# Rescheduling of vector-engine work in the SSM/MLA projection phase and in the conv-FFN group loop, with matching tensor-engine order changes

A Trainium2 kernel in raw Bass, reviewed for correctness before it was run.

## The reference

~~~python
import math
import jax
import jax.numpy as jnp
from jax import lax
import numpy as np
D_MODEL = 2048
BATCH = 1
SEQ = 256
DEPTH = 1
CHUNK = 64
MEM_LEN = 256
MIX = D_MODEL
EPS = 1e-6
NEG = -1e30
MLA_HEADS = 6
MLA_NOPE = 128
MLA_ROPE = 64
MLA_V = 128
MLA_Q_RANK = 512
MLA_KV_RANK = 256
ROPE_THETA = 10000.0
Q_BLOCK = 128
SSM_INNER = 768
SSM_HEAD_DIM = 64
SSM_HEADS = SSM_INNER // SSM_HEAD_DIM
SSM_GROUPS = 2
SSM_STATE = 128
SSM_CONV = 4
SSM_CONV_DIM = SSM_INNER + 2 * SSM_GROUPS * SSM_STATE
SWA_HEADS = 8
SWA_KV_HEADS = 2
SWA_HEAD_DIM = 64
SWA_WINDOW = 128
SWA_WINDOW_CHUNKS = SWA_WINDOW // CHUNK
X_HEADS = 4
X_HEAD_DIM = 128
D_FF = 5632
FFN_CONV = 3
MLA_COLS = MLA_Q_RANK + MLA_KV_RANK + MLA_ROPE
SSM_COLS = SSM_INNER + SSM_CONV_DIM + SSM_HEADS
SWA_COLS = (SWA_HEADS + 2 * SWA_KV_HEADS) * SWA_HEAD_DIM
IN_COLS = MLA_COLS + SSM_COLS + SWA_COLS
OUT_COLS = MLA_HEADS * MLA_V + SSM_INNER + SWA_HEADS * SWA_HEAD_DIM
kernel_name = "hybrid_mla_ssd_swa_stream_encoder"
def rmsnorm(x, g):
    xf = x.astype(jnp.float32)
    y = xf * lax.rsqrt(jnp.mean(xf * xf, axis=-1, keepdims=True) + EPS) * g.astype(jnp.float32)
    return y.astype(x.dtype)
def causal_dwconv(x, w, b):
    k_w = w.shape[0]
    seq = x.shape[1]
    xp = jnp.pad(x, ((0, 0), (k_w - 1, 0), (0, 0)))
    return sum(xp[:, k:k + seq] * w[k] for k in range(k_w)) + b
def rope_tables(positions):
    inv = ROPE_THETA ** (-jnp.arange(0, MLA_ROPE, 2, dtype=jnp.float32) / MLA_ROPE)
    ang = positions.astype(jnp.float32)[..., None] * inv
    return jnp.cos(ang)[:, :, None, :], jnp.sin(ang)[:, :, None, :]
def apply_rope(t, cos, sin):
    t1, t2 = jnp.split(t, 2, axis=-1)
    return jnp.concatenate([t1 * cos - t2 * sin, t2 * cos + t1 * sin], axis=-1).astype(t.dtype)
def chunk_causal_attention(q, k, v, scale):
    bsz, seq, heads, dk = q.shape
    dv = v.shape[-1]
    nb = seq // Q_BLOCK
    qb = q.reshape(bsz, nb, Q_BLOCK, heads, dk).swapaxes(0, 1)
    key_chunk = jnp.arange(seq) // CHUNK
    def one_block(args):
        qblk, bi = args
        s = jnp.einsum('bqhd,bkhd->bhqk', qblk, k, preferred_element_type=jnp.float32) * scale
        q_chunk = (bi * Q_BLOCK + jnp.arange(Q_BLOCK)) // CHUNK
        mask = key_chunk[None, :] <= q_chunk[:, None]
        p = jax.nn.softmax(jnp.where(mask, s, NEG), axis=-1).astype(v.dtype)
        return jnp.einsum('bhqk,bkhd->bqhd', p, v)
    o = lax.map(one_block, (qb, jnp.arange(nb)))
    return o.swapaxes(0, 1).reshape(bsz, seq, heads, dv)
def mla_mixer(p, cos, sin, q_norm, w_uq, kv_norm, w_ukv, out_norm):
    bsz, seq, _ = p.shape
    c_q, c_kv, k_r = jnp.split(p, [MLA_Q_RANK, MLA_Q_RANK + MLA_KV_RANK], axis=-1)
    q = (rmsnorm(c_q, q_norm) @ w_uq).reshape(bsz, seq, MLA_HEADS, MLA_NOPE + MLA_ROPE)
    q = jnp.concatenate([q[..., :MLA_NOPE], apply_rope(q[..., MLA_NOPE:], cos, sin)], axis=-1)
    kv = (rmsnorm(c_kv, kv_norm) @ w_ukv).reshape(bsz, seq, MLA_HEADS, MLA_NOPE + MLA_V)
    k_rope = apply_rope(k_r.reshape(bsz, seq, 1, MLA_ROPE), cos, sin)
    k = jnp.concatenate([kv[..., :MLA_NOPE],
                         jnp.broadcast_to(k_rope, (bsz, seq, MLA_HEADS, MLA_ROPE)).astype(kv.dtype)], axis=-1)
    v = kv[..., MLA_NOPE:]
    o = chunk_causal_attention(q, k, v, (MLA_NOPE + MLA_ROPE) ** -0.5)
    return rmsnorm(o.reshape(bsz, seq, MLA_HEADS * MLA_V), out_norm)
def ssd_scan(x, dt, a, b_in, c_in):
    bsz, seq, heads, hp = x.shape
    groups, n = b_in.shape[2], b_in.shape[3]
    r = heads // groups
    q = CHUNK
    nc = seq // q
    xc = x.reshape(bsz, nc, q, groups, r, hp)
    dtc = dt.reshape(bsz, nc, q, groups, r)
    ac = dtc * a.reshape(groups, r)
    bc = b_in.reshape(bsz, nc, q, groups, n)
    cc = c_in.reshape(bsz, nc, q, groups, n)
    a_cum = jnp.cumsum(ac, axis=2)
    seg = a_cum[:, :, :, None] - a_cum[:, :, None, :]
    causal = jnp.tril(jnp.ones((q, q), dtype=bool))[:, :, None, None]
    lmat = jnp.exp(jnp.where(causal, seg, -jnp.inf))
    cb = jnp.einsum('bcign,bcjgn->bcijg', cc, bc, preferred_element_type=jnp.float32)
    w = cb[..., None] * lmat * dtc[:, :, None]
    y_diag = jnp.einsum('bcijgr,bcjgrp->bcigrp', w, xc)
    decay = jnp.exp(a_cum[:, :, -1:] - a_cum)
    states = jnp.einsum('bcjgn,bcjgr,bcjgrp->bcgrpn', bc, decay * dtc, xc)
    chunk_decay = jnp.exp(a_cum[:, :, -1])
    def step(h, inp):
        s, d = inp
        return h * d[..., None, None] + s, h
    h0 = jnp.zeros((bsz, groups, r, hp, n), dtype=states.dtype)
    _, h_prev = lax.scan(step, h0, (states.swapaxes(0, 1), chunk_decay.swapaxes(0, 1)))
    h_prev = h_prev.swapaxes(0, 1)
    y_off = jnp.einsum('bcign,bcgrpn,bcigr->bcigrp', cc, h_prev, jnp.exp(a_cum))
    return (y_diag + y_off).reshape(bsz, seq, heads, hp).astype(x.dtype)
def mamba2_mixer(p, conv_w, conv_b, dt_bias, a_log, d_skip, norm_g):
    bsz, seq, _ = p.shape
    z, xbc, dt_raw = jnp.split(p, [SSM_INNER, SSM_INNER + SSM_CONV_DIM], axis=-1)
    xbc = jax.nn.silu(causal_dwconv(xbc, conv_w, conv_b))
    xs, b_in, c_in = jnp.split(xbc, [SSM_INNER, SSM_INNER + SSM_GROUPS * SSM_STATE], axis=-1)
    dt = jax.nn.softplus(dt_raw.astype(jnp.float32) + dt_bias.astype(jnp.float32))
    a = -jnp.exp(a_log.astype(jnp.float32))
    xs = xs.reshape(bsz, seq, SSM_HEADS, SSM_HEAD_DIM)
    y = ssd_scan(xs, dt, a,
                 b_in.reshape(bsz, seq, SSM_GROUPS, SSM_STATE),
                 c_in.reshape(bsz, seq, SSM_GROUPS, SSM_STATE))
    y = (y + d_skip[:, None] * xs).reshape(bsz, seq, SSM_INNER)
    return rmsnorm(y * jax.nn.silu(z), norm_g)
def swa_mixer(p, sinks, out_norm):
    bsz, seq, _ = p.shape
    nc = seq // CHUNK
    rep = SWA_HEADS // SWA_KV_HEADS
    q, k, v = jnp.split(p, [SWA_HEADS * SWA_HEAD_DIM, (SWA_HEADS + SWA_KV_HEADS) * SWA_HEAD_DIM], axis=-1)
    q = q.reshape(bsz, nc, CHUNK, SWA_KV_HEADS, rep, SWA_HEAD_DIM)
    k = k.reshape(bsz, nc, CHUNK, SWA_KV_HEADS, SWA_HEAD_DIM)
    v = v.reshape(bsz, nc, CHUNK, SWA_KV_HEADS, SWA_HEAD_DIM)
    def band(t):
        parts = [jnp.pad(t, ((0, 0), (d, 0), (0, 0), (0, 0), (0, 0)))[:, :nc]
                 for d in range(SWA_WINDOW_CHUNKS - 1, -1, -1)]
        return jnp.concatenate(parts, axis=2)
    kb, vb = band(k), band(v)
    s = jnp.einsum('bcqgrd,bckgd->bcgrqk', q, kb, preferred_element_type=jnp.float32) * SWA_HEAD_DIM ** -0.5
    dist = SWA_WINDOW_CHUNKS - 1 - jnp.arange(SWA_WINDOW_CHUNKS * CHUNK) // CHUNK
    valid = jnp.arange(nc)[:, None] >= dist[None, :]
    s = jnp.where(valid[None, :, None, None, None, :], s, NEG)
    sink = sinks.astype(jnp.float32).reshape(SWA_KV_HEADS, rep)[None, None, :, :, None, None]
    m = jnp.maximum(jnp.max(s, axis=-1, keepdims=True), sink)
    e = jnp.exp(s - m)
    pr = e / (jnp.sum(e, axis=-1, keepdims=True) + jnp.exp(sink - m))
    o = jnp.einsum('bcgrqk,bckgd->bcqgrd', pr.astype(vb.dtype), vb)
    return rmsnorm(o.reshape(bsz, seq, SWA_HEADS * SWA_HEAD_DIM), out_norm)
def cross_attention(u, m, wq, wkv, wo):
    bsz, seq, _ = u.shape
    mlen = m.shape[1]
    q = (u @ wq).reshape(bsz, seq, X_HEADS, X_HEAD_DIM)
    kv = (m @ wkv).reshape(bsz, mlen, 2, X_HEADS, X_HEAD_DIM)
    k, v = kv[:, :, 0], kv[:, :, 1]
    s = jnp.einsum('bshd,bmhd->bhsm', q, k, preferred_element_type=jnp.float32) * X_HEAD_DIM ** -0.5
    p = jax.nn.softmax(s, axis=-1).astype(v.dtype)
    o = jnp.einsum('bhsm,bmhd->bshd', p, v).reshape(bsz, seq, X_HEADS * X_HEAD_DIM)
    return o @ wo
def conv_ffn(u, w_up, conv_w, conv_b, w_down):
    hdn = causal_dwconv(u @ w_up, conv_w, conv_b)
    g, val = jnp.split(hdn, 2, axis=-1)
    return (jax.nn.silu(g) * val) @ w_down
def setup_inputs(seed: int = 0) -> dict:
    key = jax.random.key(seed)
    ks = iter(jax.random.split(key, 48))
    L = DEPTH
    def nrm(shape, scale):
        return jax.random.normal(next(ks), shape, jnp.float32) * scale
    def gain(shape):
        return 1.0 + 0.02 * jax.random.normal(next(ks), shape, jnp.float32)
    x = nrm((BATCH, SEQ, D_MODEL), 1.0)
    mem = nrm((BATCH, MEM_LEN, D_MODEL), 1.0)
    positions = jnp.broadcast_to(jnp.arange(SEQ, dtype=jnp.int32), (BATCH, SEQ))
    dt0 = jnp.exp(jax.random.uniform(next(ks), (L, SSM_HEADS), jnp.float32,
                                     minval=math.log(1e-3), maxval=math.log(1e-1)))
    ssm_dt_bias = dt0 + jnp.log(-jnp.expm1(-dt0))
    ssm_a_log = jnp.log(jax.random.uniform(next(ks), (L, SSM_HEADS), jnp.float32, minval=1.0, maxval=16.0))
    return {
        "x": x,
        "mem": mem,
        "positions": positions,
        "norm_mix": gain((L, D_MODEL)),
        "w_in": nrm((L, D_MODEL, IN_COLS), D_MODEL ** -0.5),
        "mla_q_norm": gain((L, MLA_Q_RANK)),
        "mla_w_uq": nrm((L, MLA_Q_RANK, MLA_HEADS * (MLA_NOPE + MLA_ROPE)), MLA_Q_RANK ** -0.5),
        "mla_kv_norm": gain((L, MLA_KV_RANK)),
        "mla_w_ukv": nrm((L, MLA_KV_RANK, MLA_HEADS * (MLA_NOPE + MLA_V)), MLA_KV_RANK ** -0.5),
        "mla_out_norm": gain((L, MLA_HEADS * MLA_V)),
        "ssm_conv_w": nrm((L, SSM_CONV, SSM_CONV_DIM), SSM_CONV ** -0.5),
        "ssm_conv_b": nrm((L, SSM_CONV_DIM), 0.01),
        "ssm_dt_bias": ssm_dt_bias,
        "ssm_a_log": ssm_a_log,
        "ssm_d": 1.0 + 0.1 * jax.random.normal(next(ks), (L, SSM_HEADS), jnp.float32),
        "ssm_norm": gain((L, SSM_INNER)),
        "swa_sinks": nrm((L, SWA_HEADS), 0.5),
        "swa_out_norm": gain((L, SWA_HEADS * SWA_HEAD_DIM)),
        "w_out": nrm((L, OUT_COLS, D_MODEL), OUT_COLS ** -0.5),
        "norm_cross": gain((L, D_MODEL)),
        "norm_mem": gain((L, D_MODEL)),
        "cross_wq": nrm((L, D_MODEL, X_HEADS * X_HEAD_DIM), D_MODEL ** -0.5),
        "cross_wkv": nrm((L, D_MODEL, 2 * X_HEADS * X_HEAD_DIM), D_MODEL ** -0.5),
        "cross_wo": nrm((L, X_HEADS * X_HEAD_DIM, D_MODEL), (X_HEADS * X_HEAD_DIM) ** -0.5),
        "norm_ffn": gain((L, D_MODEL)),
        "ffn_w_up": nrm((L, D_MODEL, 2 * D_FF), D_MODEL ** -0.5),
        "ffn_conv_w": nrm((L, FFN_CONV, 2 * D_FF), FFN_CONV ** -0.5),
        "ffn_conv_b": nrm((L, 2 * D_FF), 0.01),
        "ffn_w_down": nrm((L, D_FF, D_MODEL), D_FF ** -0.5),
        "norm_final": gain((D_MODEL,)),
    }
def reference(x, mem, positions, norm_mix, w_in, mla_q_norm, mla_w_uq, mla_kv_norm, mla_w_ukv,
              mla_out_norm, ssm_conv_w, ssm_conv_b, ssm_dt_bias, ssm_a_log, ssm_d, ssm_norm,
              swa_sinks, swa_out_norm, w_out, norm_cross, norm_mem, cross_wq, cross_wkv, cross_wo,
              norm_ffn, ffn_w_up, ffn_conv_w, ffn_conv_b, ffn_w_down, norm_final):
    cos, sin = rope_tables(positions)
    h = x
    for l in range(DEPTH):
        u = rmsnorm(h, norm_mix[l])
        proj = u @ w_in[l]
        p_mla, p_ssm, p_swa = jnp.split(proj, [MLA_COLS, MLA_COLS + SSM_COLS], axis=-1)
        y_a = mla_mixer(p_mla, cos, sin, mla_q_norm[l], mla_w_uq[l], mla_kv_norm[l], mla_w_ukv[l], mla_out_norm[l])
        y_b = mamba2_mixer(p_ssm, ssm_conv_w[l], ssm_conv_b[l], ssm_dt_bias[l], ssm_a_log[l], ssm_d[l], ssm_norm[l])
        y_c = swa_mixer(p_swa, swa_sinks[l], swa_out_norm[l])
        h = h + jnp.concatenate([y_a, y_b, y_c], axis=-1) @ w_out[l]
        h = h + cross_attention(rmsnorm(h, norm_cross[l]), rmsnorm(mem, norm_mem[l]),
                                cross_wq[l], cross_wkv[l], cross_wo[l])
        h = h + conv_ffn(rmsnorm(h, norm_ffn[l]), ffn_w_up[l], ffn_conv_w[l], ffn_conv_b[l], ffn_w_down[l])
    return rmsnorm(h, norm_final)
_drawn_inputs = setup_inputs
def setup_inputs(seed=0):
    import zlib
    import numpy as np
    out = dict(_drawn_inputs(seed))
    spreads = {}
    factors = {'mla_q_norm': 6.245,
     'mla_kv_norm': 4.534,
     'mla_out_norm': 5.966,
     'ssm_conv_b': 8.0,
     'ssm_norm': 6.153,
     'swa_sinks': 8.0,
     'swa_out_norm': 7.263,
     'norm_cross': 8.0,
     'norm_mem': 8.0,
     'norm_ffn': 5.06,
     'ffn_conv_b': 23.747,
     'norm_final': 7.457}
    for name, (base, spread) in spreads.items():
        noise = np.random.default_rng([zlib.crc32(name.encode()), seed]).standard_normal(out[name].shape)
        drawn = base * np.exp(spread * noise) if base else spread * noise
        out[name] = jnp.asarray(drawn.astype(out[name].dtype))
    for name, factor in factors.items():
        out[name] = (out[name] * factor).astype(out[name].dtype)
    return out
~~~

## The kernel before

This version passed the check below.

Parts that the change does not touch are left out, as marked.

~~~python
from contextlib import ExitStack
import numpy as np
import concourse.bass as bass
from concourse import mybir
F32, F32R, I32 = mybir.dt.float32, mybir.dt.float32r, mybir.dt.int32
ALU, ACT, AX = mybir.AluOpType, mybir.ActivationFunctionType, mybir.AxisListType
P = 128
T = 256
TT = T // P
D = 2048
KD = D // P
M = 256
EPS = 1e-6
NEG = -1e30
FF = 5632
FT = FF // P
RING = 3
CH = 2048
MLA_H, NOPE, ROPE, VD = 6, 128, 64, 128
SSM_H, SSM_P = 12, 64
SWA_H, SWA_D = 8, 64
X_H, X_D = 4, 128
COL_KR, COL_Z, COL_XBC, COL_DT, COL_Q = 768, 832, 1600, 2880, 2892
N_XK, N_XV, N_CQ, N_KRDT, N_XBC, N_QKV, N_ZA, N_U, N_ZB, N_OUT, N_WQ, N_WO, N_FFN = 0, 4, 8, 14, 15, 25, 31, 34, 38, 41, 57, 61, 65
GROUP = 12
GROUPS = FT // 4
LAST = N_FFN + GROUP * GROUPS
V_MIX, V_CROSS, V_FFN, V_CQ, V_CKV, V_MLA, V_SSM, V_SWA, V_CB = 0, 16, 32, 48, 52, 54, 60, 66, 70
V_ROWS_A = 80
V_CW = V_ROWS_A
V_FW = V_CW + 40
V_FB = V_FW + 3 * 2 * FT
V_MEM = V_FB + 2 * FT
V_ALL = V_MEM + 16
C_ID, C_ONE, C_MLA, C_SWA, C_CAUSAL, C_INV, C_SGN = 0, 128, 256, 640, 1024, 1408, 1409
C_ALL = 1410
A_SWA, A_MLA, A_X = 0, SWA_H, SWA_H + MLA_H
def constant_table():
# ... lines 39 to 50 left out
    c[:, C_INV] = np.tile(freq, 4)
# ... lines 52 to 55 left out
def landed(n):
    return 16 * sum(dmas_of(m) for m in range(n % RING, n + 1, RING))
def products(n):
    extra = {N_U: 3, N_U + 1: 3, N_U + 2: 6, N_U + 3: 1}
    return n + 1 + sum(v for m, v in extra.items() if m <= n)
# ... lines 61 to 63 left out
class Engine:
    def __init__(self, eng):
        self.eng, self.last = eng, None
    def mark(self, ins, signal):
        ins.then_inc(signal.sem, 1)
        signal.n = signal.n + 1
        self.last = signal
    def settle(self):
        self.eng.wait_ge(self.last.sem, self.last.n)
def encoder(nc, x, mem, positions, norm_mix, w_in, mla_q_norm, mla_w_uq, mla_kv_norm, mla_w_ukv, mla_out_norm,
# ... lines 74 to 77 left out
    with ctx:
        def sb(name, shape, dt=F32):
            return ctx.enter_context(nc.sbuf_tensor(name, shape, dt))
        signals = {}
        def S(name):
            if name not in signals:
                signals[name] = Signal(ctx.enter_context(nc.semaphore(name)))
# ... lines 85 to 96 left out
        bank = [ctx.enter_context(nc.psum_tensor(f"bank{i}", [P, 512], F32)) for i in range(8)]
# ... lines 98 to 165 left out
        def _(sp):
# ... lines 167 to 195 left out
            for k in range(3):
                sp.dma_start(vrows[0:2 * FT, 2 + k, :], ffn_conv_w[0, k].rearrange("(r c) -> r c", c=P)).then_inc(vectors, 16)
            sp.dma_start(vrows[0:2 * FT, 5, :], ffn_conv_b[0].rearrange("(r c) -> r c", c=P)).then_inc(vectors, 16)
            load(2, rows(cross_wkv)[:, :, 2 * P:3 * P], (KD, P))
            for t in range(TT):
# ... lines 201 to 208 left out
            for g in range(4):
                raw_free(N_XV + g)
                load(N_XV + g, rows(cross_wkv)[:, 4 * g:4 * g + 4, 512:1024], (4, 512))
            def load_columns(first, count, w, col):
                v = rows(w)
                with sp.Fori(0, count // RING) as i:
# ... lines 215 to 224 left out
            for lo_, hi_, col in ((0, ROPE, COL_KR), (ROPE, ROPE + SSM_H, COL_DT)):
                sp.dma_start(slot[:, :, lo_:hi_], rows(w_in)[:, :, col:col + hi_ - lo_]).then_inc(
                    S(f"raw_landed{N_KRDT % RING}").sem, 16)
            load_columns(N_XBC, 10, w_in, COL_XBC)
# ... lines 229 to 260 left out
            with sp.Fori(0, GROUPS) as i:
                for c in range(GROUP):
                    n = N_FFN + c
                    sp.wait_ge(S("lo_ready").sem, i * GROUP + (n - RING + 1))
                    if c < 8:
                        col = (c % 2) * FF + (c // 2) * P
# ... lines 267 to 275 left out
            sp.wait_ge(S("out_stored").sem, 16 * TT * 4)
        def landed_at(n, i, per):
            return landed(n) if i is None else i * (16 * per // RING) + landed(n)
        @block.scalar
        def _(act):
            a = Engine(act)
            def split(n, i=None, per=GROUP):
                act.wait_ge(S(f"raw_landed{n % RING}").sem, landed_at(n, i, per))
                if i is not None or n >= RING:
                    before = products(n - RING)
                    act.wait_ge(S("products_done").sem, before if i is None else i * per + before)
                a.mark(act.copy(hi[:, n % RING, :], raw[:, n % RING, :]), S("hi_ready"))
            def token_root(name):
                act.wait_ge(S(f"{name}_var").sem, 1)
                a.mark(act.activation(small[:, s_std:s_std + 2], small[:, s_var:s_var + 2], ACT.Sqrt), S(f"{name}_std"))
            def block_squares(name, added, cb, first):
                for t in range(TT):
                    act.wait_ge(S(added).sem, first + t)
                    if cb >= 2:
                        a.settle()
# ... lines 296 to 349 left out
            def wait_product(n):
                act.wait_ge(S("products_done").sem, products(n))
            def take(n, b, dst):
                wait_product(n)
# ... lines 354 to 377 left out
            for n in range(N_XV, N_XV + 4):
                if n > N_XV:
                    for g in (2 * (n - N_XV) - 2, 2 * (n - N_XV) - 1):
                        act.wait_ge(S("products_done").sem, products(n - 1))
                        token_hi("x", g, V_MIX, X_BANKS[g])
                split(n + 2)
# ... lines 384 to 463 left out
            def take_u(n):
# ... lines 465 to 468 left out
                for m, dst in enumerate(dsts):
                    act.wait_ge(S("products_done").sem, first + m + 1)
                    a.mark(act.copy(dst, bank[(first + m) % 3][:, 0:T]), S("tile_taken"))
            for n in range(N_ZA, N_OUT + 1):
# ... lines 473 to 492 left out
            squares("mla", o_mla, sq_mla, 6)
            act.wait_ge(S("products_done").sem, products(N_OUT - 1))
            mixer_hi("mla", o_mla, 6, uh[:, 10:16, :], V_MLA)
            for n in range(N_OUT + 1, N_OUT + 16):
                cb, step_ = (n - N_OUT - 4) // 3, (n - N_OUT - 4) % 3
                if n == N_OUT + 4:
                    act.wait_ge(S("products_done").sem, products(n - 1))
                    mixer_hi("ssm", yT, 6, ch, V_SSM)
                split(n + 2)
# ... lines 502 to 546 left out
            token_root("hf")
            def ffn_group(i, last=False):
                def at_turn(v, per):
                    return i * per + v
                def gated_hi(k):
                    act.wait_ge(S("prod_ready").sem, at_turn(k + 1 + 4, 4))
                    a.mark(act.copy(ch[:, k, :], prod[:, :]), S("gated_hi"))
                for c in range(GROUP):
# ... lines 555 to 559 left out
                    if c < 8:
                        s, v, k = c % 4, c % 2, c // 2
                        act.wait_ge(S("fconv_raw").sem, at_turn(c + 3, 8))
                        act.wait_ge(S("prod_ready").sem, at_turn(k + 3, 4))
                        tile = at_turn(v * FT + k, 4)
                        a.mark(act.activation(cacc[:, s, :], craw[:, s, :], ACT.Identity,
                                              scale=vecs[:, bass.ds(tile + (V_FW + 2 * 2 * FT), 1)],
                                              bias=vecs[:, bass.ds(tile + V_FB, 1)]), S("fconv_first"))
                        if v == 1:
                            act.wait_ge(S("fconv_done").sem, at_turn(2 * k + 1, 8))
                            a.mark(act.activation(sil[:, :], cacc[:, s - 1, :], ACT.Silu), S("silu_ready"))
                        elif k > 0:
# ... lines 572 to 583 left out
        def _(dve):
            d = Engine(dve)
            step = S("vector_step")
            def go(ins, signal=None):
                d.mark(ins, signal or step)
                d.settle()
            def split(n, i=None, per=GROUP):
                v = n + 1
                dve.wait_ge(S("hi_ready").sem, v if i is None else i * per + v)
                if i is not None or n >= RING:
                    before = products(n - RING)
                    dve.wait_ge(S("products_done").sem, before if i is None else i * per + before)
                d.mark(dve.tensor_tensor(lo[:, n % RING, :], raw[:, n % RING, :], hi[:, n % RING, :].bitcast(F32), ALU.subtract),
                       S("lo_ready"))
# ... lines 598 to 691 left out
            def take_key(n):
                dve.wait_ge(S("products_done").sem, products(n))
                d.mark(dve.tensor_tensor(kxT[:, n, :], bank[n % 3][:, 0:T], mem_scale, ALU.mult), S("key_taken"))
            dve.wait_ge(S("x_landed").sem, 32)
# ... lines 696 to 727 left out
            for n in range(N_XV, N_XV + 4):
                if n > N_XV:
                    for g in (2 * (n - N_XV) - 2, 2 * (n - N_XV) - 1):
                        dve.wait_ge(S("products_done").sem, products(n - 1))
                        token_lo("x", g, V_MIX, X_BANKS[g])
                split(n + 2)
                if n == N_XV + 2:
                    dve.wait_ge(S("sincos").sem, 1)
                    go(dve.tensor_scalar(sinT, sinT, tab[:, C_SGN:C_SGN + 1], None, ALU.mult))
            dve.wait_ge(S("products_done").sem, products(N_XV + 3))
            for g in (6, 7):
                token_lo("x", g, V_MIX, X_BANKS[g])
# ... lines 740 to 750 left out
            def conv_rest(n):
# ... lines 752 to 754 left out
                for k in (1, 2, 3):
                    col = V_CW + 10 * (3 - k) + c
                    go(dve.scalar_tensor_tensor(out=convacc[:, s, k:T], in0=convraw[:, s, 0:T - k], scalar=vecs[:, col:col + 1],
                                                in1=convacc[:, s, k:T], op0=ALU.mult, op1=ALU.add),
                       S("conv_done") if k == 3 else None)
            def rotate(tile):
                for q in range(4):
                    d.mark(dve.tensor_copy(rot[32 * q:32 * q + 32, :], tile[32 * (q ^ 1):32 * (q ^ 1) + 32, :]), step)
                d.settle()
                go(dve.tensor_tensor(rot, rot, sinT, ALU.mult))
                go(dve.tensor_tensor(tile, tile, cosT, ALU.mult))
                go(dve.tensor_tensor(tile, tile, rot, ALU.add), S("rotated"))
            H = slice(0, SSM_H)
            r0, r1, r2, r3 = (dt_rows[H, k, :] for k in range(4))
            for n in range(N_XBC, N_XBC + 10):
# ... lines 770 to 776 left out
                if n == 17:
                    dve.wait_ge(S("dt_exp").sem, 1)
                    go(dve.tensor_scalar(r3, r2, 1.0, None, ALU.add))
                    go(dve.tensor_scalar(r1, r3, -1.0, None, ALU.add), S("dt_w"))
                    go(dve.tensor_scalar(acum[H, :], r1, 0.0, None, ALU.is_equal))
                    go(dve.tensor_tensor(r1, r1, acum[H, :], ALU.add))
                    go(dve.reciprocal(r1, r1))
                if n == 19:
                    dve.wait_ge(S("dt_ln").sem, 1)
                    go(dve.tensor_tensor(r3, r3, acum[H, :], ALU.add))
                    go(dve.tensor_tensor(r3, r3, r1, ALU.mult))
                    go(dve.tensor_tensor(r3, r3, r2, ALU.mult))
                    go(dve.tensor_tensor(r0, r0, r3, ALU.add))
                if n == 20:
                    dve.wait_ge(S("a_exp").sem, 1)
                    go(dve.tensor_scalar(r1, r0, row12[:, 2:3], -1.0, ALU.mult, ALU.mult))
                    for t in range(TT):
                        go(dve.tensor_tensor_scan(acum[H, t * P:(t + 1) * P], tab[H, C_ONE:C_ONE + P], r1[:, t * P:(t + 1) * P], 0.0,
                                                  ALU.mult, ALU.add))
                    go(dve.tensor_scalar(r2, acum[H, :], -1.0, None, ALU.mult))
                    go(dve.tensor_scalar(r3[:, 0:P], r2[:, 0:P], acum[H, P - 1:P], None, ALU.add), S("dt_rows_ready"))
                if n == 21:
                    feature_var("cq", 7, rtmp_a, 512)
                    feature_var("ckv", 6, rtmp_b, 256)
                if n == 22:
                    dve.wait_ge(S("dt_turned").sem, 1)
                    go(dve.tensor_copy(small[:, s_cols:s_cols + 60], bank[6][:, 0:60]), S("dt_cols_ready"))
                if n == 23:
                    feature_scale("cq", cq_raw[:, 0:4, :], 4, rtmp_a)
                conv_rest(n)
                if n == 18:
                    dve.wait_ge(S("kr_parts").sem, 2)
                    rotate(krT)
                if n == 24:
                    feature_scale("ckv", cq_raw[:, 4:6, :], 2, rtmp_b)
            split(N_QKV + 2)
            feature_lo("cq", cq_raw, 4, ch, cl, V_CQ)
            for g in range(2):
                dve.wait_ge(S("cb_done").sem, g + 1)
                go(dve.tensor_tensor(cbm[:, g, :], bank[3 + g][:, 0:384], tab[:, C_CAUSAL:C_CAUSAL + 384], ALU.mult), S("cb_masked"))
            split(N_QKV + 3)
            feature_lo("ckv", cq_raw[:, 4:6, :], 2, ch[:, 4:6, :], cl[:, 4:6, :], V_CKV)
            def ssd_seg(h):
                na0, na1, ea0 = (small[:, s_cols + 12 * k + h:s_cols + 12 * k + h + 1] for k in (2, 3, 4))
                b, e = bank[3 + h % 2], dec[:, h % 4, :]
                dve.wait_ge(S("acum_spread").sem, h + 1)
                if h >= 4:
                    dve.wait_ge(S("ssd_used").sem, h - 3)
                d.mark(dve.tensor_scalar(e[:, 0:P], b[:, 0:P], na0, 0.0, ALU.add, ALU.min), step)
                d.mark(dve.tensor_scalar(e[:, P:T], b[:, P:T], ea0, 0.0, ALU.add, ALU.min), step)
                d.mark(dve.tensor_scalar(e[:, T:T + P], b[:, P:T], na1, 0.0, ALU.add, ALU.min), S("seg_ready"))
            def ssd_weigh(h):
                dt0, dt1 = (small[:, s_cols + 12 * k + h:s_cols + 12 * k + h + 1] for k in (0, 1))
                e, g = dec[:, h % 4, :], h // 6
                dve.wait_ge(S("decay_ready").sem, h + 1)
                d.mark(dve.scalar_tensor_tensor(out=e[:, 0:T], in0=e[:, 0:T], scalar=dt0, in1=cbm[:, g, 0:T],
                                                op0=ALU.mult, op1=ALU.mult), step)
                d.mark(dve.scalar_tensor_tensor(out=e[:, T:T + P], in0=e[:, T:T + P], scalar=dt1, in1=cbm[:, g, T:T + P],
                                                op0=ALU.mult, op1=ALU.mult), S("ssd_weights"))
            def take_y(pair):
                dve.wait_ge(S("ssd_used").sem, 2 * pair + 2)
                d.mark(dve.scalar_tensor_tensor(out=yT[:, pair, :], in0=xbcT[:, pair, :], scalar=small[:, s_dcol + pair:s_dcol + pair + 1],
                                                in1=bank[5 + pair % 2][:, 0:T], op0=ALU.mult, op1=ALU.add), S("y_taken"))
            def take_vm(t):
                dve.wait_ge(S("products_done").sem, products(N_U + 2) + t + 1)
                d.mark(dve.tensor_copy(vm[:, t, 0:512], bank[3][:, :]), S("vm_ready"))
                d.mark(dve.tensor_copy(vm[:, t, 512:768], bank[4][:, 0:256]), S("vm_ready"))
            for n in range(N_SSD, N_OUT + 1):
# ... lines 845 to 854 left out
                pair = pair_of(n)
                if pair is not None:
                    for j in (2 * pair, 2 * pair + 1):
                        attend_mask(j)
# ... lines 859 to 861 left out
                if n < N_SSD + 6:
                    for h in (2 * (n - N_SSD), 2 * (n - N_SSD) + 1):
                        ssd_weigh(h)
                if pair is not None:
                    for j in (2 * pair, 2 * pair + 1):
                        attend_norm(j)
# ... lines 868 to 883 left out
            def add_mixed(n, pair, cb, c):
                dve.wait_ge(S("products_done").sem, products(n))
                for t in range(TT):
                    block_ = hres[:, t, cb * 512:(cb + 1) * 512]
# ... lines 888 to 891 left out
            for n in range(N_OUT + 1, N_OUT + 16):
# ... lines 893 to 909 left out
                if cb >= 0 and step_ == 2:
                    if cb == 0:
                        d.settle()
                    add_mixed(n - 1, (2 * cb + 1) % 4, cb, 2)
                if cb >= 1 and step_ == 0:
                    d.settle()
                    add_mixed(n - 1, 2 * cb % 4, cb - 1, 4)
                if cb >= 1 and step_ == 1:
                    for g in (2 * cb - 2, 2 * cb - 1):
                        token_lo("hx", g, V_CROSS, hx_bank(g))
            def add_bank(b, t, cb, signal):
                d.mark(dve.tensor_tensor(hres[:, t, cb * 512:(cb + 1) * 512], hres[:, t, cb * 512:(cb + 1) * 512], bank[b][:, :],
                                         ALU.add), signal)
            d.settle()
            add_mixed(N_OUT + 15, 0, 3, 4)
            split(N_WQ + 2)
# ... lines 926 to 938 left out
            def cross_lo(k):
                dve.wait_ge(S("out_copied").sem, A_X // 2 + k + 1)
                d.mark(dve.tensor_tensor(cl[:, 2 * k:2 * k + 2, :], bank[7][:, :].rearrange("p (a b) -> p a b", b=T),
                                         ch[:, 2 * k:2 * k + 2, :].bitcast(F32), ALU.subtract), S("cross_lo"))
            cross_lo(0)
            attend_mask(A_X + 2)
            attend_mask(A_X + 3)
            attend_norm(A_X + 2)
            attend_norm(A_X + 3)
            cross_lo(1)
            for n in range(N_WO, N_WO + 4):
                cb = n - N_WO
                split(n + 2)
                if cb >= 2:
                    for g in (2 * cb - 4, 2 * cb - 3):
                        token_lo("hf", g, V_FFN, g)
                dve.wait_ge(S("products_done").sem, products(n))
                for t in range(TT):
                    add_bank(2 * cb + t, t, cb, S("cross_added"))
            for g in range(4, 8):
                token_lo("hf", g, V_FFN, g)
            sum_parts("hf")
            token_rsqrt("hf")
            diagonal("hf", hf_diag)
            dve.wait_ge(S("hf_spread").sem, 1)
            go(dve.tensor_copy(hf_scale, bank[3][:, 0:T]))
            dve.sem_inc(S("prod_ready").sem, 4)
            dve.sem_inc(S("fconv_raw").sem, 2)
            def ffn_group(i, last=False):
                def at_turn(v, per):
                    return i * per + v
                for c in range(GROUP):
                    n = N_FFN + c
                    if c == 8:
                        gated_lo(3, at_turn)
                    if not (last and c >= GROUP - 2):
                        split(n + 2, i, GROUP)
                    if c < 8:
                        s, v, k = c % 4, c % 2, c // 2
                        dve.wait_ge(S("products_done").sem, at_turn(products(n), GROUP))
                        go(dve.tensor_tensor(craw[:, s, :], bank[c % 2][:, 0:T], hf_scale, ALU.mult), S("fconv_raw"))
                        dve.wait_ge(S("fconv_first").sem, at_turn(c + 1, 8))
                        for tap in (1, 2):
                            col = at_turn(v * FT + k + (V_FW + (2 - tap) * 2 * FT), 4)
                            go(dve.scalar_tensor_tensor(out=cacc[:, s, tap:T], in0=craw[:, s, 0:T - tap], scalar=vecs[:, bass.ds(col, 1)],
                                                        in1=cacc[:, s, tap:T], op0=ALU.mult, op1=ALU.add),
                               S("fconv_done") if tap == 2 else None)
                        if v == 0 and k > 0:
                            gated_lo(k - 1, at_turn)
                        if v == 1:
                            dve.wait_ge(S("silu_ready").sem, at_turn(k + 1, 4))
                            go(dve.tensor_tensor(prod[:, :], sil[:, :], cacc[:, s, :], ALU.mult), S("prod_ready"))
                    if c >= 9:
                        for cb in ((c - 9,) if c < 11 else (2, 3)):
                            dve.wait_ge(S("products_done").sem, at_turn(products(N_FFN + 8 + cb), GROUP))
                            for t in range(TT):
                                add_bank(FFN_BANKS[cb] + t, t, cb, S("ffn_added"))
                            if last:
                                d.settle()
                                for t in range(TT):
                                    cols = slice(cb * 512, (cb + 1) * 512)
                                    d.mark(dve.tensor_tensor(hwork[:, t, cols], hres[:, t, cols], gfin[:, cols], ALU.mult), step)
            def gated_lo(k, at_turn):
                dve.wait_ge(S("gated_hi").sem, at_turn(k + 1, 4))
                d.mark(dve.tensor_tensor(cl[:, k, :], prod[:, :], ch[:, k, :].bitcast(F32), ALU.subtract), S("gated_lo"))
            per = {S("lo_ready"): GROUP, S("fconv_done"): 8, S("prod_ready"): 4, S("gated_lo"): 4, S("ffn_added"): 8,
                   S("fconv_raw"): 8, step: 8}
            start = {s: s.n for s in per}
            start[S("prod_ready")], start[S("fconv_raw")] = 4, 2
            with dve.Fori(0, GROUPS - 1) as i:
                for s in per:
                    s.n = i * per[s] + start[s]
                ffn_group(i)
            for s in per:
                s.n = start[s] + per[s] * (GROUPS - 1)
            dve.wait_ge(S("gfin_landed").sem, 16)
            ffn_group(GROUPS - 1, True)
            sum_parts("final")
            token_rsqrt("final", S("final_r"))
            for cb in range(4):
                c = slice(cb * 512, (cb + 1) * 512)
                d.mark(dve.tensor_scalar(hwork[:, 1, c], hwork[:, 1, c], small[:, s_r + 1:s_r + 2], None, ALU.mult), S("out_ready1"))
        @block.tensor
        def _(pe):
            done = S("products_done").sem
            def ready(n, i=None, per=0):
                pe.wait_ge(S("lo_ready").sem, n + 1 if i is None else i * per + n + 1)
            def three(dst, wh, wl, xh, xl, start, stop, stationary_x=False):
                if stationary_x:
                    pe.matmul(dst, xh, wh, start=start, stop=False)
                    pe.matmul(dst, xh, wl, start=False, stop=False)
                    return pe.matmul(dst, xl, wh, start=False, stop=stop)
                pe.matmul(dst, wh, xh, start=start, stop=False)
                pe.matmul(dst, wh, xl, start=False, stop=False)
                return pe.matmul(dst, wl, xh, start=False, stop=stop)
            def tile_product(n, b, cols=P, mid=None, lo_signal=None, ks=(0, KD)):
                s = n % RING
                for k in range(*ks):
                    if k == KD // 2 and mid:
                        mid()
                    if lo_signal and k % 2 == 0:
                        pe.wait_ge(S(lo_signal).sem, k + 2)
                    last = three(bank[b][0:cols, 0:T], hi[:, s, k * P:k * P + cols], lo[:, s, k * P:k * P + cols],
                                 uh[:, k, :], ul[:, k, :], k == 0, k == KD - 1)
                if ks[1] == KD:
                    last.then_inc(done, 1)
            def row_product(n, xh, xl, k0, b0, start, stop, signal=True, ks=range(4), mid=None):
                s = n % RING
                for t in range(TT):
                    if t == 1 and mid:
                        mid()
                    for k in ks:
                        last = three(bank[b0 + t][:, :], hi[:, s, k * 512:(k + 1) * 512], lo[:, s, k * 512:(k + 1) * 512],
                                     xh[:, k0 + k, t * P:(t + 1) * P], xl[:, k0 + k, t * P:(t + 1) * P],
                                     start and k == ks[0], stop and k == ks[-1], stationary_x=True)
                if signal:
                    last.then_inc(done, 1)
# ... lines 1056 to 1071 left out
            def turn_scaled(name, src, diag, g, b):
# ... lines 1073 to 1077 left out
                last.then_inc(S(f"{name}_turned").sem, 1)
            def spread_scale(name, diag, b):
                pe.wait_ge(S(f"{name}_diagonal").sem, TT)
                for t in range(TT):
                    last = pe.matmul(bank[b][:, t * P:(t + 1) * P], ones, diag[:, t, :], start=True, stop=True)
                last.then_inc(S(f"{name}_spread").sem, 1)
            def token_sums(name, sq, n, col):
                for t in range(TT):
                    for k in range(n):
# ... lines 1087 to 1151 left out
            for n in range(N_XK, N_XK + 4):
# ... lines 1153 to 1156 left out
                if n == 1:
                    pe.wait_ge(S("vectors_landed").sem, N_VECTORS)
                    for k, (r, col) in enumerate(((V_ROWS_A, 0), (40, V_CW), (88, V_FW), (88, V_FW + 88), (88, V_FW + 176), (88, V_FB))):
                        last = pe.transpose(bank[3][:, col:col + r], vrows[0:r, k, :], tab[0:r, C_ID:C_ID + r])
                    last.then_inc(S("vecs_turned").sem, 1)
                if n == 1:
                    spread_scale("mem", mem_diag, 4)
            for n in range(N_XV, N_XV + 4):
                ready(n)
# ... lines 1166 to 1178 left out
            for n in range(N_CQ, N_CQ + 6):
                ready(n)
                if n >= N_CQ + 3:
                    pe.wait_ge(S("tile_taken").sem, n - N_CQ - 2)
                tile_product(n, n % 3, lo_signal=with_lo)
                with_lo = None
            ready(N_KRDT)
            pe.wait_ge(S("tile_taken").sem, 4)
            tile_product(N_KRDT, N_KRDT % 3, ROPE + SSM_H)
            def w_in_tile(n, mid=None):
                ready(n)
                pe.wait_ge(S("tile_taken").sem, TAKEN_XBC + n - N_XBC - 2)
                tile_product(n, n % 3, mid=mid)
            def turn_x(b):
                pe.wait_ge(S("xbc_ready").sem, 2 * b + 2)
                for k in (2 * b, 2 * b + 1):
                    for t in range(TT):
                        o = (k % 2) * T + t * P
                        last = pe.transpose(bank[3 + b][:, o:o + P], xbcT[:, k, t * P:(t + 1) * P], ident)
                last.then_inc(S("xbc_turned").sem, 1)
            for n in range(N_XBC, N_QKV + 2):
                if n == 21:
                    square_sum("cq", sq_cq, 4, 7)
                    square_sum("ckv", sq_ckv, 2, 6)
                if n == 22:
                    pe.wait_ge(S("dt_rows_ready").sem, 1)
                    pe.wait_ge(S("ckv_var").sem, 1)
                    for k, (row, t) in enumerate(((0, 0), (0, 1), (2, 0), (2, 1), (3, 0))):
                        last = pe.transpose(bank[6][:, 12 * k:12 * k + 12], dt_rows[0:SSM_H, row, t * P:(t + 1) * P],
                                            tab[0:SSM_H, C_ID:C_ID + SSM_H])
                    last.then_inc(S("dt_turned").sem, 1)
                if n in (22, 23, 24):
                    pe.wait_ge(S("vx_ready").sem, 2)
                    turn_x(n - 22)
                if n == 26:
                    pe.wait_ge(S("x_tok_ready").sem, 6)
                    pe.wait_ge(S("xbc_ready").sem, 10)
                    for g in range(2):
                        b = bank[3 + g]
                        pe.matmul(b[:, 0:T], xbcT[:, 6 + g, 0:P], xbcT[:, 8 + g, :], start=True, stop=True)
                        pe.matmul(b[:, T:T + P], xbcT[:, 6 + g, P:T], xbcT[:, 8 + g, P:T], start=True, stop=True).then_inc(S("cb_done").sem, 1)
                w_in_tile(n)
            def spread(h):
                if h < 2:
                    pe.wait_ge(S("cb_masked").sem, h + 1)
                else:
                    pe.wait_ge(S("seg_ready").sem, h - 1)
                pe.matmul(bank[3 + h % 2][:, 0:T], tab[0:SSM_H, C_ID + h:C_ID + h + 1].to_broadcast([SSM_H, P]), acum[0:SSM_H, :],
                          start=True, stop=True).then_inc(S("acum_spread").sem, 1)
            def ssd_y(h):
                pair, r = h // 2, 64 * (h % 2)
# ... lines 1230 to 1236 left out
                e = dec[:, h % 4, :]
                pe.matmul(b[r:r + 64, 0:P], x_tok[:, 0, h * 64:(h + 1) * 64], e[:, 0:P], start=True, stop=True)
                pe.matmul(b[r:r + 64, P:T], x_tok[:, 0, h * 64:(h + 1) * 64], e[:, P:T], start=True, stop=False)
                pe.matmul(b[r:r + 64, P:T], x_tok[:, 1, h * 64:(h + 1) * 64], e[:, T:T + P], start=False, stop=True).then_inc(S("ssd_used").sem, 1)
            def latent_tile(index, w0, wcols, k0, kn_, s):
                pe.wait_ge(S("tile_taken").sem, TAKEN_U + index - 2)
                b = bank[(products(N_U - 1) + index) % 3]
                for k in range(kn_):
                    o = w0 + k * wcols
                    last = three(b[:, 0:T], hi[:, s, o:o + P], lo[:, s, o:o + P], ch[:, k0 + k, :], cl[:, k0 + k, :], k == 0, k == kn_ - 1)
                last.then_inc(done, 1)
            def latent_values(t, s):
                for b, c0, c1 in ((3, 0, 512), (4, 512, 768)):
                    for k in range(2):
                        o = k * MLA_H * VD
                        last = three(bank[b][:, 0:c1 - c0], hi[:, s, o + c0:o + c1], lo[:, s, o + c0:o + c1],
                                     ch[:, 4 + k, t * P:(t + 1) * P], cl[:, 4 + k, t * P:(t + 1) * P], k == 0, k == 1,
                                     stationary_x=True)
                last.then_inc(done, 1)
            for n in range(N_SSD, N_OUT):
# ... lines 1257 to 1376 left out
            ready(N_WO)
            row_product(N_WO, ch, cl, 0, 0, True, False, signal=False, ks=range(2))
            both(turn_probs, A_X // 2 + 1)
            ready(N_WO + 1)
            row_product(N_WO + 1, ch, cl, 0, 2, True, False, signal=False, ks=range(2))
            both(head_out, A_X // 2 + 1)
            pe.wait_ge(S("cross_lo").sem, 2)
            for cb in (0, 1):
                row_product(N_WO + cb, ch, cl, 0, 2 * cb, False, True, ks=range(2, 4))
            def turn_hf(cb):
                turn_block("hf", "cross_added", cb, TT * cb + TT, lambda g: g)
            for cb in (2, 3):
                ready(N_WO + cb)
                row_product(N_WO + cb, ch, cl, 0, 2 * cb, True, True, mid=lambda: turn_hf(cb - 2))
            turn_hf(2)
            def ffn_group(i, first=False):
                for c in range(8):
                    n = N_FFN + c
                    if first and c == 0:
                        ready(N_FFN)
                        pe.wait_ge(S("hf_lo").sem, 8)
                        tile_product(N_FFN, 0, ks=(0, 8))
                        turn_hf(3)
                        pe.wait_ge(S("hf_lo").sem, 12)
                        tile_product(N_FFN, 0, ks=(8, 12))
                        ready(N_FFN + 1)
                        tile_product(N_FFN + 1, 1, ks=(0, 12))
                        pe.wait_ge(S("hf_lo").sem, 16)
                        tile_product(N_FFN, 0, ks=(12, KD))
                        tile_product(N_FFN + 1, 1, ks=(12, KD))
                        spread_scale("hf", hf_diag, 3)
                    if first and c < 2:
                        continue
                    ready(n, i, GROUP)
                    pe.wait_ge(S("fconv_raw").sem, i * 8 + (c + 1))
                    tile_product(n, c % 2)
                for c in (8, 9):
                    pe.wait_ge(S("gated_lo").sem, i * 4 + 3)
                    ready(N_FFN + c, i, GROUP)
                    row_product(N_FFN + c, ch, cl, 0, FFN_BANKS[c - 8], True, False, signal=False, ks=range(3))
                pe.wait_ge(S("gated_lo").sem, i * 4 + 4)
                for c in (8, 9):
                    row_product(N_FFN + c, ch, cl, 0, FFN_BANKS[c - 8], False, True, ks=range(3, 4))
                for c in (10, 11):
                    ready(N_FFN + c, i, GROUP)
                    if c == 11:
                        pe.wait_ge(S("ffn_added").sem, i * 8 + 2)
                    row_product(N_FFN + c, ch, cl, 0, FFN_BANKS[c - 8], True, True)
            ffn_group(0, True)
            with pe.Fori(1, GROUPS) as i:
                ffn_group(i)
X_BANKS = (1, 3, 6, 7, 0, 1, 3, 6)
FFN_BANKS = (2, 4, 6, 2)
WQ_BANKS = (2, 7, 0, 1)
OUT_CHUNKS = [(3, cb) for cb in range(4)] + [(g, cb) for cb in range(4) for g in range(3)]
N_VECTORS = 16 * (1 + 9 + 1 + 3 + 1)
TAKEN_XBC = 7
TAKEN_U = TAKEN_XBC + 16 + 3
N_SSD = 27
N_PAIR = 33
# ... lines 1437 to 1453 left out
_INS = ['x', 'mem', 'positions', 'norm_mix', 'w_in', 'mla_q_norm', 'mla_w_uq', 'mla_kv_norm', 'mla_w_ukv',
# ... lines 1455 to 1457 left out
def kernel(**inputs):
# ... lines 1459 to 1464 left out
    for name in _INS:
        arr = _np.ascontiguousarray(inputs[name])
        arrays[f"in_{name}_dram"] = arr
        args.append(nc.dram_tensor(f"in_{name}_dram", arr.shape, _mybir.dt.from_np(arr.dtype), kind="ExternalInput").ap())
    arrays["table_dram"] = constant_table()
    args.append(nc.dram_tensor("table_dram", (P, C_ALL), F32, kind="ExternalInput").ap())
    args.append(nc.dram_tensor("out_0_dram", (1, T, D), F32, kind="ExternalOutput").ap())
# ... lines 1472 to 1475 left out
~~~

## The change

The change takes vector-engine work off the critical path. The rotation of `krT` and the turn of the dt columns move later in the projection phase. In the FFN, the two remaining filter taps of tile `c - 1` now run while tile `c` is being multiplied, so the vector engine no longer stalls on the scalar engine's first tap. Group 0 is peeled, so the split of tile `N_FFN + 2` can be issued before the `hf` scale arrives, and the tensor engine spreads that scale earlier.

~~~diff
--- before.py
+++ after.py
@@ -797,21 +797,20 @@
                     go(dve.tensor_scalar(r3[:, 0:P], r2[:, 0:P], acum[H, P - 1:P], None, ALU.add), S("dt_rows_ready"))
                 if n == 21:
                     feature_var("cq", 7, rtmp_a, 512)
                     feature_var("ckv", 6, rtmp_b, 256)
-                if n == 22:
+                if n == 23:
                     dve.wait_ge(S("dt_turned").sem, 1)
                     go(dve.tensor_copy(small[:, s_cols:s_cols + 60], bank[6][:, 0:60]), S("dt_cols_ready"))
                 if n == 23:
                     feature_scale("cq", cq_raw[:, 0:4, :], 4, rtmp_a)
                 conv_rest(n)
-                if n == 18:
-                    dve.wait_ge(S("kr_parts").sem, 2)
-                    rotate(krT)
                 if n == 24:
                     feature_scale("ckv", cq_raw[:, 4:6, :], 2, rtmp_b)
             split(N_QKV + 2)
             feature_lo("cq", cq_raw, 4, ch, cl, V_CQ)
+            dve.wait_ge(S("kr_parts").sem, 2)
+            rotate(krT)
             for g in range(2):
                 dve.wait_ge(S("cb_done").sem, g + 1)
                 go(dve.tensor_tensor(cbm[:, g, :], bank[3 + g][:, 0:384], tab[:, C_CAUSAL:C_CAUSAL + 384], ALU.mult), S("cb_masked"))
             split(N_QKV + 3)
@@ -959,36 +958,43 @@
                 token_lo("hf", g, V_FFN, g)
             sum_parts("hf")
             token_rsqrt("hf")
             diagonal("hf", hf_diag)
+            split(N_FFN + 2)
             dve.wait_ge(S("hf_spread").sem, 1)
             go(dve.tensor_copy(hf_scale, bank[3][:, 0:T]))
             dve.sem_inc(S("prod_ready").sem, 4)
             dve.sem_inc(S("fconv_raw").sem, 2)
-            def ffn_group(i, last=False):
+            def ffn_group(i, first=False, last=False):
                 def at_turn(v, per):
                     return i * per + v
+                def filter_rest(c):
+                    s, v, k = c % 4, c % 2, c // 2
+                    dve.wait_ge(S("fconv_first").sem, at_turn(c + 1, 8))
+                    d.settle()
+                    for tap in (1, 2):
+                        col = at_turn(v * FT + k + (V_FW + (2 - tap) * 2 * FT), 4)
+                        go(dve.scalar_tensor_tensor(out=cacc[:, s, tap:T], in0=craw[:, s, 0:T - tap], scalar=vecs[:, bass.ds(col, 1)],
+                                                    in1=cacc[:, s, tap:T], op0=ALU.mult, op1=ALU.add),
+                           S("fconv_done") if tap == 2 else None)
+                    if v == 0 and k > 0:
+                        gated_lo(k - 1, at_turn)
+                    if v == 1:
+                        dve.wait_ge(S("silu_ready").sem, at_turn(k + 1, 4))
+                        go(dve.tensor_tensor(prod[:, :], sil[:, :], cacc[:, s, :], ALU.mult), S("prod_ready"))
                 for c in range(GROUP):
                     n = N_FFN + c
                     if c == 8:
+                        filter_rest(7)
+                    if not (last and c >= GROUP - 2) and not (first and c == 0):
+                        split(n + 2, i, GROUP)
+                    if 0 < c < 8:
+                        filter_rest(c - 1)
+                    if c < 8:
+                        dve.wait_ge(S("products_done").sem, at_turn(products(n), GROUP))
+                        d.mark(dve.tensor_tensor(craw[:, c % 4, :], bank[c % 2][:, 0:T], hf_scale, ALU.mult), S("fconv_raw"))
+                    if c == 8:
                         gated_lo(3, at_turn)
-                    if not (last and c >= GROUP - 2):
-                        split(n + 2, i, GROUP)
-                    if c < 8:
-                        s, v, k = c % 4, c % 2, c // 2
-                        dve.wait_ge(S("products_done").sem, at_turn(products(n), GROUP))
-                        go(dve.tensor_tensor(craw[:, s, :], bank[c % 2][:, 0:T], hf_scale, ALU.mult), S("fconv_raw"))
-                        dve.wait_ge(S("fconv_first").sem, at_turn(c + 1, 8))
-                        for tap in (1, 2):
-                            col = at_turn(v * FT + k + (V_FW + (2 - tap) * 2 * FT), 4)
-                            go(dve.scalar_tensor_tensor(out=cacc[:, s, tap:T], in0=craw[:, s, 0:T - tap], scalar=vecs[:, bass.ds(col, 1)],
-                                                        in1=cacc[:, s, tap:T], op0=ALU.mult, op1=ALU.add),
-                               S("fconv_done") if tap == 2 else None)
-                        if v == 0 and k > 0:
-                            gated_lo(k - 1, at_turn)
-                        if v == 1:
-                            dve.wait_ge(S("silu_ready").sem, at_turn(k + 1, 4))
-                            go(dve.tensor_tensor(prod[:, :], sil[:, :], cacc[:, s, :], ALU.mult), S("prod_ready"))
                     if c >= 9:
                         for cb in ((c - 9,) if c < 11 else (2, 3)):
                             dve.wait_ge(S("products_done").sem, at_turn(products(N_FFN + 8 + cb), GROUP))
                             for t in range(TT):
@@ -1004,16 +1010,19 @@
             per = {S("lo_ready"): GROUP, S("fconv_done"): 8, S("prod_ready"): 4, S("gated_lo"): 4, S("ffn_added"): 8,
                    S("fconv_raw"): 8, step: 8}
             start = {s: s.n for s in per}
             start[S("prod_ready")], start[S("fconv_raw")] = 4, 2
-            with dve.Fori(0, GROUPS - 1) as i:
+            for s in per:
+                s.n = start[s]
+            ffn_group(0, first=True)
+            with dve.Fori(1, GROUPS - 1) as i:
                 for s in per:
                     s.n = i * per[s] + start[s]
                 ffn_group(i)
             for s in per:
                 s.n = start[s] + per[s] * (GROUPS - 1)
             dve.wait_ge(S("gfin_landed").sem, 16)
-            ffn_group(GROUPS - 1, True)
+            ffn_group(GROUPS - 1, last=True)
             sum_parts("final")
             token_rsqrt("final", S("final_r"))
             for cb in range(4):
                 c = slice(cb * 512, (cb + 1) * 512)
@@ -1199,9 +1208,9 @@
             for n in range(N_XBC, N_QKV + 2):
                 if n == 21:
                     square_sum("cq", sq_cq, 4, 7)
                     square_sum("ckv", sq_ckv, 2, 6)
-                if n == 22:
+                if n == 23:
                     pe.wait_ge(S("dt_rows_ready").sem, 1)
                     pe.wait_ge(S("ckv_var").sem, 1)
                     for k, (row, t) in enumerate(((0, 0), (0, 1), (2, 0), (2, 1), (3, 0))):
                         last = pe.transpose(bank[6][:, 12 * k:12 * k + 12], dt_rows[0:SSM_H, row, t * P:(t + 1) * P],
@@ -1402,10 +1411,10 @@
                         ready(N_FFN + 1)
                         tile_product(N_FFN + 1, 1, ks=(0, 12))
                         pe.wait_ge(S("hf_lo").sem, 16)
                         tile_product(N_FFN, 0, ks=(12, KD))
+                        spread_scale("hf", hf_diag, 3)
                         tile_product(N_FFN + 1, 1, ks=(12, KD))
-                        spread_scale("hf", hf_diag, 3)
                     if first and c < 2:
                         continue
                     ready(n, i, GROUP)
                     pe.wait_ge(S("fconv_raw").sem, i * 8 + (c + 1))
~~~

## The check

The check is the build for the chip, then a run in the instruction-level simulator with its race detector on. The run must end, and the outputs must be finite and agree with the reference within bounds. The ways it can end:

A. it passes
B. a data race: two accesses to the same memory (SBUF, PSUM or DRAM) that nothing orders, a PSUM bank conflict among them
C. a semaphore race: a wait that different increments can meet, or an increment or clear that is not ordered with a wait and can change what the wait sees
D. deadlock or hang: instructions wait on each other for ever, whether the build finds the cycle, the simulator stops, or the run times out
E. NaN or inf turns up in an output or on the way
F. wrong values: finite, but they differ from the reference by more than the check allows
G. a read of memory that was never written or still holds another tile's data, or an access out of bounds
H. the build refuses the kernel: no space, an operand or instruction that the hardware rules do not allow, or a check of the builder such as low-precision accumulation
I. the chip stops the program with an error

## The review, before the run

**Least trusted place: the `lo_ready` bookkeeping around the peeled group.**
- `Engine.mark` increments the hardware semaphore and the Python-side `signal.n`. `settle` waits for `self.last.n` on whichever signal was marked last.
- Before the FFN, tiles 0 to `N_FFN + 1` = 66 have been split, so `lo_ready` is 67.
- The new `split(N_FFN + 2)` makes it 68. Only afterwards does `start = {s: s.n for s in per}` run, so `start[lo_ready]` is 68. The override line corrects only `prod_ready` and `fconv_raw`.
- Group 0 skips the split at c = 0 and issues 11. The semaphore ends at 68 + 11 = 79, which is 67 + 12.
- The loop then sets `s.n = i * per[s] + start[s]`. For i = 1 that is 12 + 68 = 80, one more than was ever signalled. Groups 1 to 9 issue all 12 splits, so the excess stays at one. The last group inherits it through `start[s] + per[s] * (GROUPS - 1)`.

**Whether the wrong count is used.**
- In the old loop every split was followed by a `go` on `fconv_raw`, so no `settle` landed on `lo_ready`.
- In the new loop, for 0 < c < 8, `split(n + 2, i, GROUP)` is immediately followed by `filter_rest(c - 1)`. That function waits for `fconv_first` and then calls `d.settle()`, with `lo_ready` as the last signal.
- Group 0, c = 1: the wait is for 69 and the semaphore reaches 69. This is right.
- Group 1, c = 1: two splits bring the semaphore to 81, but the tracked value is 82. Only the vector engine increments `lo_ready`, and it is the engine waiting.
- The other engines then stall behind it: the tensor engine on `ready` and `fconv_raw`, the scalar engine on `fconv_raw`, and SP on `lo_ready`.

**Other counts per group.** `fconv_done` 8, `prod_ready` 4, `gated_lo` 4, `ffn_added` 8, `fconv_raw` 8 and `step` 8 (one per first tap) all match `per`. Their starts are taken before any FFN increment, or overridden to 4 and 2.

**FFN buffers.**
- `craw` has four slots. Slot reuse is safe because `filter_rest(c - 4)` has already waited for the scalar engine's `fconv_first` and settled its taps.
- `cacc` reuse is held by the scalar engine's wait `prod_ready >= at_turn(k + 3, 4)`, which means product k - 2 is done.
- `sil` and `prod` have one slot each. `gated_hi(k - 1)` precedes the next silu, and `gated_lo(k - 1)` precedes the next product.
- Banks 0 and 1 are protected by `pe.wait_ge(S("fconv_raw").sem, i * 8 + (c + 1))`. The increment rides on the reading instruction, so dropping the immediate settle is harmless there.
- The taps' read of `craw` does need an order after its write; the wait for `fconv_first` gives it, because the scalar engine's first tap has itself waited for that write on `fconv_raw`. The vector-engine skill page says a same-engine read after write is not ordered by the pipeline drain.

**Filter order across engines.** The silu at c = 2k + 1 needs `fconv_done` of tile 2k, which the vector engine produces before `craw` of 2k + 1. `filter_rest(7)` runs before the c = 8 split. There is no cycle here.

**Early `spread_scale`.** It needs `hf_diagonal`, which the vector engine signals before its new split. That split needs `hi_ready` and products through tile 64, and neither depends on the spread. Bank 3 has been drained by the `token_lo` calls. Tile `N_FFN + 1` accumulates in bank 1, so the inserted group does not disturb it.

**dt turn moved to n = 23.** Both engines moved together. The tensor engine still waits for `dt_rows_ready` and `ckv_var` before writing bank 6. The columns are read from `ssd_seg`, much later. A scalar-engine wait on `dt_cols_ready` in the omitted lines is a small residual risk.

**krT rotation.** It still waits for `kr_parts` and appears to remain the first `rotated` increment. A hidden early wait on `rotated` is possible, and it too would end as a hang.

**Shapes, dtypes, numerics.** The tap expressions, column offsets and operands are unchanged.

Chances: A 3, B 3, C 1, D 90, E 0.5, F 1, G 0.5, H 0.5, I 0.5.

Forecast: D.

## The result

The version deadlocked.

~~~text
DeadlockException: Deadlock detected!
simulate(): machine quiescent with 40 timeline(s) still parked — deadlock:
  core 0 I-1214: parked on SemWait { wait: SyncWait { sync_type: semaphore, id: 189, ant_name: Some("fconv_raw"), wait_mode: sem_ge_reg, wait_value: None, wait_reg: Some("Activation_tmp_1211") }, receive_overhead_ns: 4 }
  core 0 I-7182: parked on DeviceAcquire { device: Engine { engine: PE, component: WAIT_STAGE }, role: OTHER, parts: DeviceParts { mask: 65535, mode: 0 } }
  core 0 I-7182: parked on SemWait { wait: SyncWait { sync_type: semaphore, id: 189, ant_name: Some("fconv_raw"), wait_mode: sem_ge_reg, wait_value: None, wait_reg: Some("PE_tmp_7179") }, receive_overhead_ns: 29 }
  core 0 I-7183: parked on DeviceAcquire { device: Engine { engine: PE, component: WAIT_STAGE }, role: OTHER, parts: DeviceParts { mask: 65535, mode: 0 } }
  core 0 I-7184: parked on DeviceAcquire { device: Engine { engine: PE, component: WAIT_STAGE }, role: OTHER, parts: DeviceParts { mask: 65535, mode: 0 } }
  core 0 I-7185: parked on DeviceAcquire { device: Engine { engine: PE, component: WAIT_STAGE }, role: OTHER, parts: DeviceParts { mask: 65535, mode: 0 } }
  core 0 I-7186: parked on DeviceAcquire { device: Engine { engine: PE, component: WAIT_STAGE }, role: OTHER, parts: DeviceParts { mask: 65535, mode: 0 } }
  core 0 I-7187: parked on DeviceAcquire { device: Engine { engine: PE, component: WAIT_STAGE }, role: OTHER, parts: DeviceParts { mask: 65535, mode: 0 } }
  core 0 I-7188: parked on DeviceAcquire { device: Engine { engine: PE, component: WAIT_STAGE }, role: OTHER, parts: DeviceParts { mask: 65535, mode: 0 } }
  core 0 I-7189: parked on DeviceAcquire { device: Engine { engine: PE, component: WAIT_STAGE }, role: OTHER, parts: DeviceParts { mask: 65535, mode: 0 } }
  core 0 I-7197: parked on DeviceAcquire { device: Engine { engine: PE, component: WAIT_STAGE }, role: OTHER, pa
~~~

## The repair

A later version passed the same check. Against the failing version:

~~~diff
--- before.py
+++ after.py
@@ -1008,18 +1008,19 @@
                 dve.wait_ge(S("gated_hi").sem, at_turn(k + 1, 4))
                 d.mark(dve.tensor_tensor(cl[:, k, :], prod[:, :], ch[:, k, :].bitcast(F32), ALU.subtract), S("gated_lo"))
             per = {S("lo_ready"): GROUP, S("fconv_done"): 8, S("prod_ready"): 4, S("gated_lo"): 4, S("ffn_added"): 8,
                    S("fconv_raw"): 8, step: 8}
             start = {s: s.n for s in per}
             start[S("prod_ready")], start[S("fconv_raw")] = 4, 2
             for s in per:
                 s.n = start[s]
             ffn_group(0, first=True)
+            start[S("lo_ready")] -= 1
             with dve.Fori(1, GROUPS - 1) as i:
                 for s in per:
                     s.n = i * per[s] + start[s]
                 ffn_group(i)
             for s in per:
                 s.n = start[s] + per[s] * (GROUPS - 1)
             dve.wait_ge(S("gfin_landed").sem, 16)
             ffn_group(GROUPS - 1, last=True)
             sum_parts("final")
~~~

## Why

**The fault.** The vector engine's Python-side count of `lo_ready` is one too high from group 1 on. `mark` raises both the hardware semaphore and `signal.n`, and `settle` waits for `self.last.n` of whichever signal was marked last.

- Tiles 0 to 66 are split before the FFN, which gives `lo_ready` 67. That fits the tensor engine's `ready(n)`, which waits for `n + 1`.
- The new `split(N_FFN + 2)` makes it 68. Then `start = {s: s.n for s in per}` records 68 for `lo_ready`.
- Group 0 skips its split at c = 0 and issues 11 splits. The semaphore ends at 79.
- The loop begins at i = 1 with `s.n = i * per[s] + start[s]`, which is 12 + 68 = 80. Moving one split out of the group changed the start value, but the turn length stayed at `GROUP`.

**The stop, in vector-engine code order for group 1.**

1. At c = 0 the split brings the semaphore to 80 and the tracked count to 81. The `craw` write then raises `fconv_raw` to 11: 2 from `sem_inc`, 8 from group 0 and 1 here.
2. At c = 1 the split brings the semaphore to 81 and the tracked count to 82.
3. `filter_rest(0)` follows. Its `fconv_first` wait is for 9, which the scalar engine can meet from `fconv_raw` 11. Then `d.settle()` waits for `lo_ready` 82.
4. Only after that would the c = 1 `craw` write raise `fconv_raw` to 12. The next `lo_ready` increment, the c = 2 split, comes later still.

So the vector engine waits for an increment that only its own later code can make. Group 0 does not show this: at c = 1 its settle waits for 69 and the semaphore holds 69.

**The message.** The others wait on the vector engine. In group 1 the scalar engine at c = 1 waits for `fconv_raw` at `at_turn(c + 3, 8)`, which is 12. The tensor engine passes c = 0 to 2 with waits for 9, 10 and 11. At c = 3 its `ready` wait for 81 is met, and its `fconv_raw` wait is for 12. Both find 11. The printed lines show these two waiters, with `Activation_tmp_1211` and `PE_tmp_7179` as wait registers. The `DeviceAcquire` lines are PE instructions held at its wait stage. The vector engine's own wait is not among the printed entries, and the text is cut before all 40 are listed.

**The repair.** The single added line `start[S("lo_ready")] -= 1` runs after group 0, so group 0 keeps its correct base of 68. From i = 1 the base is 67. The loop then starts at 12 + 67 = 79, the true value. The last group starts at 67 + 12 · 10 = 187, which is also right. This cures the fault: the settle still waits for the split just issued, but for a number that will be reached.

Everything else in the change stayed in the version that passed: the later `krT` rotation, the dt turn at n = 23, the earlier `spread_scale`, the split before the scale and `filter_rest` with its settle. None of these needed altering.

**Not settled.** The message does not print the vector engine's wait or any semaphore value. The number 82 comes from the code; the repair, which lowers the tracked base by one and passes, agrees with it.

## On a chip

Yes: a wait for a count that no remaining reachable instruction can supply would hang the kernel on a chip as well. This rests on the code and on the Trainium skill's page "Debugging Trainium Hangs", which lists unsatisfiable semaphore waits as a cause of hangs; no chip run is shown.

## The review in hindsight

The review named the fault and the letter. The deciding step was to compare two numbers at the loop's first trip: the semaphore "ends at 68 + 11 = 79", while the tracked base is "12 + 68 = 80". It then asked whether any `settle` uses that base, and found the one in `filter_rest` directly after a split, with 82 wanted and 81 present.

Two side statements are loose. "In the old loop every split was followed by a `go` on `fconv_raw`" holds only for c below 8. The splits at c = 8 to 11 are followed by no such `go` within their group. The conclusion survives, because the only explicit settle there comes after `add_bank` has marked `ffn_added`.

The review also lists the tensor engine as stalled "on `ready` and `fconv_raw`". Counted out for group 1, c = 3, `ready` wants 81 and is met, so the stall there is on `fconv_raw` alone, as the message shows.

## What to carry to other kernels

When a trip is peeled from a loop and one increment is moved ahead of it, recompute for each semaphore the value at the end of the peeled trip and compare it with the base formula at the first remaining trip. A software count that is one too high can lie unused until a wait reads it, so also check which signal was marked last before every added generic wait such as `settle`. In a deadlock listing, the printed waiters may be only the victims; look for the engine that should have made the increment they lack.
